# A change to a kernel

A Trainium2 kernel in Tile for eight cores. Each change is traced through the code before it is run; then its result is given, and at the end why.

## The inputs

From the reference program:

~~~python
D_MODEL = 1024
BATCH = 1
SEQ = 512
DEPTH = 1
HEAD_DIM = 64
NSA_HEADS = 6
NSA_KV_HEADS = 2
NSA_GROUP = NSA_HEADS // NSA_KV_HEADS
CMP_BLOCK = 32
CMP_STRIDE = 16
CMP_HIDDEN = 256
SLC_BLOCK = 64
SLC_TOPN = 8
WIN = 512
NSA_QB = 64
FORCE_SCORE = 1e9
DIL_PAIRS = ((128, 1), (512, 4), (2048, 16))
DIL_HPG = 2
DIL_HEADS = DIL_HPG * len(DIL_PAIRS)
DIL_QB = 128
HG_HEADS = 4
HG_DIM = 64
HG_CHUNK = 64
LB_TINY = 1e-30
D_FF = 4 * D_MODEL
PLE_DIM = 256
EPS = 1e-6
NEG = -1e30
NSA_Q_W = NSA_HEADS * HEAD_DIM
NSA_KV_W = NSA_KV_HEADS * HEAD_DIM
DIL_W = DIL_HEADS * HEAD_DIM
HG_W = HG_HEADS * HG_DIM
IN_WIDTHS = (NSA_Q_W,) + (NSA_KV_W,) * 6 + (3 * NSA_HEADS,) + (DIL_W,) * 3 + (HG_W,) * 4
IN_TOTAL = sum(IN_WIDTHS)
MIX_W = NSA_Q_W + DIL_W + HG_W
kernel_name = 'hybrid_nsa_dilated_hgrn2_parallel'
_drawn_inputs = setup_float32
def setup_float32(seed: int = 0) -> dict:
    key = jax.random.key(0)
    ks = jax.random.split(key, 18)
    f32 = jnp.float32
    def nrm(k, shape, fan_in):
        return jax.random.normal(k, shape, f32) * (fan_in ** -0.5)
    def gain(k, shape):
        return 1.0 + 0.05 * jax.random.normal(k, shape, f32)
    return {
        'x': jax.random.normal(ks[0], (BATCH, SEQ, D_MODEL), f32),
        'p': jax.random.normal(ks[1], (DEPTH, BATCH, SEQ, PLE_DIM), f32),
        'w_in': nrm(ks[2], (DEPTH, D_MODEL, IN_TOTAL), D_MODEL),
        'w_out': nrm(ks[3], (DEPTH, MIX_W, D_MODEL), MIX_W),
        'cmp_pos': 0.02 * jax.random.normal(ks[4], (DEPTH, 2, CMP_BLOCK, HEAD_DIM), f32),
        'cmp_w1': nrm(ks[5], (DEPTH, 2, CMP_BLOCK * HEAD_DIM, CMP_HIDDEN), CMP_BLOCK * HEAD_DIM),
        'cmp_w2': nrm(ks[6], (DEPTH, 2, CMP_HIDDEN, HEAD_DIM), CMP_HIDDEN),
        'hg_lb': 0.1 * jax.random.normal(ks[7], (DEPTH, HG_W), f32),
        'g_pre_mix': gain(ks[8], (DEPTH, D_MODEL)),
        'g_post_mix': gain(ks[9], (DEPTH, D_MODEL)),
        'g_pre_mlp': gain(ks[10], (DEPTH, D_MODEL)),
        'g_post_mlp': gain(ks[11], (DEPTH, D_MODEL)),
        'w_up': nrm(ks[12], (DEPTH, D_MODEL, D_FF), D_MODEL),
        'w_down': nrm(ks[13], (DEPTH, D_FF, D_MODEL), D_FF),
        'g_ple': gain(ks[14], (DEPTH, D_MODEL)),
        'w_ple_gate': nrm(ks[15], (DEPTH, D_MODEL, D_MODEL), D_MODEL),
        'w_ple_proj': nrm(ks[16], (DEPTH, PLE_DIM, D_MODEL), PLE_DIM),
    }
def setup_float32(seed=0):
    import zlib
    import numpy as np
    out = dict(_drawn_inputs(seed))
    spreads = {}
    factors = {'cmp_pos': 6.727, 'g_ple': 23.925}
    for name, (base, spread) in spreads.items():
        noise = np.random.default_rng([zlib.crc32(name.encode()), seed]).standard_normal(out[name].shape)
        drawn = base * np.exp(spread * noise) if base else spread * noise
        out[name] = jnp.asarray(drawn.astype(out[name].dtype))
    for name, factor in factors.items():
        out[name] = (out[name] * factor).astype(out[name].dtype)
    return out
def setup_inputs():
    return {k: jnp.asarray(v).astype(jnp.bfloat16) for k, v in setup_float32(0).items()}
~~~

## The kernel

This version passes the check below. Parts that the changes do not touch are left out, as marked.

~~~python
import ml_dtypes
import numpy as np
import concourse.bass as bass
from concourse import mybir
BF = mybir.dt.bfloat16
F32 = mybir.dt.float32
ALU = mybir.AluOpType
ACT = mybir.ActivationFunctionType
AX = mybir.AxisListType
G8 = [list(range(8))]
EPS = 1e-6
BIG = 1e30
NQ, NKC, NKS, NVS, NGATE = 0, 384, 640, 768, 1152
DQ, DK, DV, HQ, HF, HI, HGG = 1170, 1554, 1938, 2322, 2578, 2834, 3090
def input_shard_spec():
    eight = ("core_a", "core_b", "hbm")
    return {
        "p": (None, None, eight, None),
        "w_up": (None, None, eight),
        "w_down": (None, eight, None),
    }
def _tables():
# ... lines 23 to 65 left out
    const = np.concatenate([np.eye(128), np.full((128, 128), 1.0 / 1024), np.kron(np.eye(2), np.full((64, 64), 1.0 / 64))], 1).astype(bf)
    return nsa, small, dil, msk.reshape(128, 448).astype(bf), sh, const
def kernel(tc, ins, outs):
    nc = tc.nc
    V, S, P, T = nc.vector, nc.scalar, nc.gpsimd, nc.tensor
# ... lines 71 to 82 left out
    hgn = pid // 2
    with (
        tc.sbuf_pool(name="sb", bufs=1) as sb,
        tc.sbuf_pool(name="wk", bufs=2) as wk,
        tc.psum_pool(name="ps", bufs=1) as psp,
    ):
        S.preload_act_table_set("natural_log_exp_and_others")
        early_cm = tc.sbuf_pool(name="early", bufs=1)
        early = early_cm.__enter__()
        def ps(name, dt=F32, tag="n"):
            return psp.tile([128, 2048 // (4 if dt == F32 else 2)], dt, name=name, tag=tag, bufs={"n": 2, "t": 1, "o": 1, "c": 1, "d": 1, "h": 2}[tag])
        persist = {"const", "wup", "wdn", "eps", "send", "recvt", "gT", "xr", "pph", "gs", "xO", "whg", "wpp", "pT",
                   "wo8", "pin", "xo", "wgt", "gl"}
        cur = [early]
        def tl(shape, name, dt=BF):
            return (sb if name in persist else cur[0]).tile(shape, dt, name=name)
        def ld(out, in_, eng=None):
            (eng or nc.sync).dma_start(out=out, in_=in_)
        W = ins["w_in"][0].rearrange("(k p) c -> p k c", p=128)
        x = tl([128, 4, 1024], "x")
        xin = ins["x"][0].rearrange("(t p) d -> p t d", p=128)
        gbc = tl([128, 1024], "gbc")
        const = tl([128, 384], "const")
        gl = tl([56, 128], "gl")
        ld(x[:, 0, :], xin[:, 0, :])
        ld(gbc[:], ins["g_pre_mix"][0:1, :].to_broadcast([128, 1024]), S)
        ld(x[:, 1, :], xin[:, 1, :])
        ld(const[:], t_const[:, :], S)
        ld(x[:, 2, :], xin[:, 2, :])
        ld(x[:, 3, :], xin[:, 3, :], S)
        ident = const[:, 0:128]
        ones1k = const[:, 128:256]
        ones64 = const[:, 256:384]
        small = tl([128, 100], "small", F32)
# ... lines 117 to 128 left out
        dilm = tl([128, 768], "dilm", F32)
        xo = tl([64, 1024], "xo")
        pin = tl([64, 256], "pin")
        whg = tl([128, 8, 256], "whg")
        wo8 = tl([128, 8, 1024], "wo8")
        wup = tl([128, 8, 512], "wup")
        wdn = tl([128, 4, 1024], "wdn")
        wpp = tl([128, 2, 1024], "wpp")
        wgt = tl([128, 8, 1024], "wgt")
        wo = ins["w_out"][0]
        ld(wV[:, :, 0:64], W[:, :, bass.ds(NVS + kv * 64 + br * 256, 64)])
        ld(wV[:, :, 64:128], W[:, :, bass.ds(HI + hgn * 64, 64)])
# ... lines 141 to 148 left out
        for gi, nm_ in enumerate(["g_pre_mix", "g_post_mix", "g_pre_mlp", "g_post_mlp", "g_ple"]):
# ... lines 150 to 174 left out
        eps = tl([128, 1], "eps", F32)
# ... lines 176 to 196 left out
        zz = tl([128, 512], "zz")
        V.memset(zz[:], 0.0)
        def warm(n, src, tag):
            pw = ps("pw", tag=tag)
            for _ in range(n):
                T.matmul(pw[:], zz[:, 0:128], src, start=True, stop=True)
# ... lines 203 to 210 left out
        def x_s(t):
            junk = wk.tile([128, 1024], BF, name="junk", tag="junk")
            S.activation(junk[:], x[:, t, :], ACT.Square, accum_out=ssq[:, t:t + 1])
            S.activation(rs0[:, t:t + 1], ssq[:, t:t + 1], ACT.Ln, bias=eps[:], scale=1.0 / 1024)
            S.activation(rs0[:, t:t + 1], rs0[:, t:t + 1], ACT.Exp, scale=-0.5)
        def x_g(t):
            xgs[t] = wk.tile([128, 1024], BF, name="xg", tag="xg")
            V.tensor_tensor(xgs[t][:], x[:, t, :], gbc[:], ALU.mult)
        def x_n(t):
            xns[t] = wk.tile([128, 1024], BF, name="xn", tag="xn")
            V.tensor_scalar(xns[t][:], xgs[t][:], rs0[:, t:t + 1], None, ALU.mult)
        def x_t(t):
            pt = ps("pt", BF, "n")
            for k in range(8):
                T.transpose(pt[:, 128 * k:128 * k + 128], xns[t][:, 128 * k:128 * k + 128], ident)
            (S.copy if t == 2 else V.tensor_copy)(xT[:, :, 128 * t:128 * t + 128], pt[:].rearrange("p (k t) -> p k t", k=8))
        vt = tl([128, 4, 192], "vt")
        PV = {}
        def x_v(t):
            if t % 2 == 0:
                PV[0] = ps("pv", tag="d")
            pv = PV[0]
            for k in range(8):
                T.matmul(pv[:, 192 * (t % 2):192 * (t % 2) + 192], xT[:, k, 128 * t:128 * t + 128], wV[:, k, 0:192], start=(k == 0), stop=(k == 7))
            if t % 2 == 1:
                S.copy(vt[:, t - 1:t + 1, :].rearrange("p t f -> p (t f)"), pv[:, 0:384])
        with tc.manual_schedule(engines={mybir.EngineType.Activation, mybir.EngineType.DVE}):
            x_s(0), x_g(0), x_s(1), x_g(1), x_n(0), x_s(2), x_n(1), x_g(2), x_t(0), x_s(3), x_g(3), x_n(2), x_t(1), x_n(3), x_t(2), x_t(3)
        x_v(0), x_v(1), x_v(2), x_v(3)
# ... lines 240 to 248 left out
        P.tensor_copy(xC[:].rearrange("p k (c a) -> p (k c) a", a=16),
                      xH[:].rearrange("p k (c w a) -> p (k c) w a", w=2, a=16)[:, :, bass.ds(br, 1), :].rearrange("p k w a -> p k (w a)"))
        xO = tl([128, 8, 64], "xO")
        P.tensor_copy(xO[:], xT[:, :, bass.ds(pid * 64, 64)])
        gT = tl([128, 56], "gT")
        def gain(i, a=0, b=8):
            return gT[:, 8 * i + a:8 * i + b].unsqueeze(2).to_broadcast([128, b - a, 64])
        def proj(out, w, xx):
            for k in range(8):
                T.matmul(out, w(k), xx(k), start=(k == 0), stop=(k == 7))
        def late_loads():
            P.tensor_copy(wo8[0:1, 1, 0:1], A['kca'][0:1, 0, 0:1])
            P.tensor_copy(wo8[0:1, 3, 0:1], A['kca'][0:1, 0, 0:1])
            P.tensor_copy(wo8[64:65, 3, 0:1], A['kca'][0:1, 0, 0:1])
            P.tensor_copy(wo8[0:1, 5, 0:1], A['kca'][0:1, 0, 0:1])
            P.tensor_copy(wo8[64:65, 5, 0:1], A['kca'][0:1, 0, 0:1])
            P.tensor_copy(wo8[0:1, 7, 0:1], A['kca'][0:1, 0, 0:1])
            ld(wo8[:, 1, :], wo[192 * 1:192 * 1 + 128, :])
            ld(wo8[0:64, 2 + 1, :], wo[192 * 1 + 128:192 * 1 + 192, :])
            ld(wo8[64:128, 2 + 1, :], wo[640 + 64 * 1:704 + 64 * 1, :])
            ld(wo8[0:64, 4 + 1, :], wo[384 + 64 * 1:448 + 64 * 1, :])
            ld(wo8[64:128, 4 + 1, :], wo[512 + 64 * 1:576 + 64 * 1, :])
            ld(wo8[:, 6 + 1, :], wo[768 + 128 * 1:896 + 128 * 1, :])
        A = {}
        def cmp_a():
            pgl = ps("pgl", BF, "c")
            T.transpose(pgl[:, 0:56], gl[:], ident[0:56, 0:56])
            V.tensor_copy(gT[:], pgl[:, 0:56])
            pc = ps("pc", tag="c")
            proj(pc[:], lambda k: wcmp[:, k, :], lambda k: xT[:, k, :])
            yield
            S.copy(kcs[0:64, 0, :], pc[0:64, :])
            S.copy(kcs[64:128, 0, 0:511], pc[0:64, 1:512])
            S.copy(kcs[0:64, 1, :], pc[64:128, :])
            S.copy(kcs[64:128, 1, 0:511], pc[64:128, 1:512])
            yield
            ph = ps("ph", tag="c")
            for lp in range(16):
                T.matmul(ph[0:64, 62:63], w1s[:, lp, :], gT[:, 40 + lp:41 + lp], start=(lp == 0), stop=(lp == 15))
            for lp in range(16):
                T.matmul(ph[0:64, 0:62].rearrange("p (h n) -> p h n", h=2), w1s[:, lp, :],
                         kcs[:, :, 2 * lp:2 * lp + 16 * 30 + 1:16], start=(lp == 0), stop=(lp == 15))
            yield
            pb = tl([64, 1], "pb", F32)
            V.tensor_copy(pb[:], ph[0:64, 62:63])
            z = tl([64, 62], "z", F32)
            V.tensor_scalar(z[:], ph[0:64, 0:62], pb[:], None, ALU.add)
            ze = tl([64, 62], "ze", F32)
            S.activation(ze[:], z[:], ACT.Exp, scale=-1.0)
            yield
            V.tensor_scalar(ze[:], ze[:], 1e30, 1.0, ALU.min, ALU.add)
            V.reciprocal(ze[:], ze[:])
            hid = tl([64, 62], "hid")
            V.tensor_tensor(hid[:], z[:], ze[:], ALU.mult)
            yield
            pk = ps("pk", tag="c")
            T.matmul(pk[0:64, 0:62], w2s[:], hid[:], start=True, stop=True)
            V.tensor_copy(kcp[:, :, 0:31].rearrange("p (k r) n -> p k r n", k=2), pk[0:64, 0:62].rearrange("p (k n) -> p k n", k=2).unsqueeze(2).to_broadcast([64, 2, 4, 31]))
            kca = tl([64, 8, 32], "kca")
            with tc.collective(replica_groups=G8, shared_outs=[kca[:]], sems=1) as cc:
                (recv,) = cc.sems
                cc.remote_dma_broadcast_einops(kca[:], kcp[:], remote_sem=recv, rearrange="R p S f -> S p R f")
                cc.wait_inc(recv, 16, acquire=[kca[:]])
            A["kca"] = kca
            late_loads()
        def cmp_b():
            kca, qC = A["kca"], A["qC"]
            yield
            pcs = ps("pcs", tag="c")
            for h in range(3):
                for r in range(4):
                    T.matmul(pcs[:, 31 * h:31 * h + 31], qC[:, h, :], kca[:, r, 0:31], start=(r == 0), stop=(r == 3))
            for r in range(4):
                T.matmul(pcs[0:31, 96:160], kca[:, 4 + r, 0:31], ident[0:64, 0:64], start=(r == 0), stop=(r == 3))
            cs_ = tl([128, 3, 31], "cs_", F32)
            V.tensor_tensor(cs_[:].rearrange("p h n -> p (h n)"), pcs[:, 0:93], small[:, 0:93], ALU.add)
            vc = tl([31, 64], "vc")
            V.tensor_copy(vc[:], pcs[0:31, 96:160])
            cmx = tl([128, 3], "cmx", F32)
            V.tensor_reduce(cmx[:], cs_[:], AX.X, ALU.max)
            V.tensor_tensor(cs_[:], cs_[:], cmx[:].unsqueeze(2).to_broadcast([128, 3, 31]), ALU.subtract)
            cp = tl([128, 3, 31], "cp", F32)
            S.activation(cp[:], cs_[:], ACT.Exp)
            yield
            cden = tl([128, 3], "cden", F32)
            V.tensor_reduce(cden[:], cp[:], AX.X, ALU.add)
            V.reciprocal(cden[:], cden[:])
            V.tensor_tensor(cden[:], cden[:], A["gv"][:], ALU.mult)
            cpb = tl([128, 3, 32], "cpb")
            V.tensor_tensor(cpb[:, :, 0:31], cp[:], cden[:].unsqueeze(2).to_broadcast([128, 3, 31]), ALU.mult)
            yield
            pct = ps("pct", BF, "c")
            for h in range(3):
                T.transpose(pct[0:31, 128 * h:128 * h + 128], cpb[:, h, 0:31], ident)
            cpT = tl([31, 384], "cpT")
            V.tensor_copy(cpT[:], pct[0:31, 0:384])
            yield
            pco = ps("pco", tag="c")
            T.matmul(pco[0:64, 0:128], vc[:], cpT[:, 0:128], start=True, stop=True)
            T.matmul(pco[64:128, 0:128], vc[:], cpT[:, 128:256], start=True, stop=True)
            T.matmul(pco[0:64, 128:256], vc[:], cpT[:, 256:384], start=True, stop=True)
            S.copy(send[:, :, 64:80], pco[:, 0:128].rearrange("p (s a) -> p s a", a=16))
            V.tensor_copy(send[0:64, :, 80:96], pco[0:64, 128:256].rearrange("p (s a) -> p s a", a=16))
        kT = tl([64, 512], "kT")
        k0T = tl([64, 512], "k0T")
        qT = tl([64, 3, 256], "qT")
        def nsa_q():
            pq = ps("pq")
            proj(pq[:, 0:256], lambda k: wq[:, k, 0:128], lambda k: xH[:, k, :])
            proj(pq[0:64, 256:512], lambda k: wq[:, k, 128:192], lambda k: xH[:, k, :])
            yield
# ... lines 360 to 388 left out
        U = {}
        def nsa_s(u):
# ... lines 391 to 394 left out
            ss = wk.tile([128, 512], F32, name="ss", tag="ss", bufs=3)
            mx = wk.tile([128, 1], F32, name="mx", tag="mx", bufs=6)
            V.tensor_tensor_reduce(ss[:, 0:nk], pS[:, 0:nk], nm[:, h, off:off + nk], 1.0, -3e38, ALU.add, ALU.max, mx[:])
            nmx = wk.tile([128, 1], F32, name="nmx", tag="nmx", bufs=6)
            V.tensor_scalar(nmx[:], mx[:], -1.0, None, ALU.mult)
            pr = wk.tile([128, 512], BF, name="pr", tag="pr", bufs=4)
            den = wk.tile([128, 1], F32, name="den", tag="den", bufs=6)
            S.activation(pr[:, 0:nk], ss[:, 0:nk], ACT.Exp, bias=nmx[:], accum_out=den[:])
            U[u] = (pr, den)
        def nsa_n(u):
            i, h = units[u]
            nk = 256 * (i + 1)
            pr, den = U[u]
            V.reciprocal(den[:], den[:])
            dg = wk.tile([128, 128], BF, name="dg", tag="dg", bufs=3)
            V.tensor_scalar(dg[:], ident, den[:], A["gsel"][:, i, h:h + 1], ALU.mult, ALU.mult)
            U[u] = (pr, dg)
        def nsa_t(u):
            i, h = units[u]
            nk = 256 * (i + 1)
            pr, dg = U[u]
            ptp = ps("ptp", tag="t")
            for kt in range(nk // 128):
                T.matmul(ptp[:, 128 * kt:128 * kt + 128], pr[:, 128 * kt:128 * kt + 128], dg[:], start=True, stop=True)
            prT = wk.tile([128, 512], BF, name="prT", tag="prT", bufs=4)
            S.copy(prT[:, 0:nk], ptp[:, 0:nk])
            U[u] = prT
        def nsa_pv(u):
            i, h = units[u]
            nk = 256 * (i + 1)
            if "oab" not in A:
                A["oab"] = ps("oab", tag="o")
            oab = A["oab"]
            od = oab[64 * h:64 * h + 64, 128 * i:128 * i + 128] if h < 2 else oab[0:64, 256 + 128 * i:384 + 128 * i]
            for kt in range(nk // 128):
                T.matmul(od, vt[:, kt, 0:64], U[u][:, 128 * kt:128 * kt + 128], start=(kt == 0), stop=(kt == nk // 128 - 1))
# ... lines 431 to 510 left out
        def hg_b():
# ... lines 512 to 524 left out
            for b in range(4):
# ... lines 526 to 531 left out
                else:
                    pac = wk.tile([128, 448], BF, name="pac", tag="pac")
# ... lines 534 to 549 left out
        def dil():
# ... lines 551 to 564 left out
            pS0 = ps("pS0", tag="d")
            T.matmul(pS0[:], dq[:, 0, :], k0T[:], start=True, stop=True)
            V.tensor_tensor_reduce(sd[:, 0:512], pS0[:], dilm[:, 0:512], 1.0, -3e38, ALU.add, ALU.max, dm[:, 0:1])
            yield
            pS1 = ps("pS1", tag="d")
            for g in range(2):
                T.matmul(pS1[:, 128 * g:128 * g + 128], dq[:, 1 + g, :], dk[:, g, :], start=True, stop=True)
            segs = [(0, 512), (512, 640), (640, 768)]
            for g, (a, e) in enumerate(segs[1:]):
                V.tensor_tensor_reduce(sd[:, a:e], pS1[:, 128 * g:128 * g + 128], dilm[:, a:e], 1.0, -3e38, ALU.add, ALU.max, dm[:, g + 1:g + 2])
            yield "pdv"
            pdv = ps("pdv", tag="d")
            proj(pdv[:, 0:128], lambda k: xD[:, k, :], lambda k: wV[:, k, 192:320])
            dv = tl([128, 2, 64], "dv")
            S.copy(dv[:].rearrange("p a b -> p (a b)"), pdv[:, 0:128])
            ndm = tl([128, 1], "ndm", F32)
            V.tensor_reduce(ndm[:], dm[:, 0:3], AX.X, ALU.max, negate=True)
            dden = tl([128, 1], "dden", F32)
            dp = tl([128, 768], "dp")
            S.activation(dp[:], sd[:], ACT.Exp, bias=ndm[:], accum_out=dden[:])
            yield
            V.reciprocal(dden[:], dden[:])
            V.tensor_scalar(dp[:], dp[:], dden[:], None, ALU.mult)
            yield
            pdt = ps("pdt", BF, "d")
            for i in range(6):
                T.transpose(pdt[:, 128 * i:128 * i + 128], dp[:, 128 * i:128 * i + 128], ident)
            dpT = tl([128, 768], "dpT")
            S.copy(dpT[:, 0:384], pdt[:, 0:384])
            V.tensor_copy(dpT[:, 384:768], pdt[:, 384:768])
            yield
            pdo = ps("pdo", tag="d")
            for kt in range(4):
                T.matmul(pdo[0:64, 0:128], vt[:, kt, 128:192], dpT[:, 128 * kt:128 * kt + 128], start=(kt == 0), stop=(kt == 3))
            T.matmul(pdo[64:128, 0:128], dv[:, 0, :], dpT[:, 512:640], start=True, stop=True)
            T.matmul(pdo[64:128, 128:256], dv[:, 1, :], dpT[:, 640:768], start=True, stop=True)
            S.copy(send[:, :, 96:112], pdo[:, 0:128].rearrange("p (s a) -> p s a", a=16))
            V.tensor_copy(send[64:128, :, 80:96], pdo[64:128, 128:256].rearrange("p (s a) -> p s a", a=16))
        xr = tl([128, 8, 64], "xr")
        pT = tl([128, 2, 64], "pT")
        pph = tl([128, 512], "pph", F32)
        gs = tl([128, 128], "gs", F32)
        def own():
            yield
            pxo = ps("pxo", BF, "t")
            for k in range(8):
                T.transpose(pxo[:, 64 * k:64 * k + 64], xo[:, 128 * k:128 * k + 128], ident[0:64, 0:64])
            S.copy(xr[:].rearrange("p k t -> p (k t)"), pxo[:, 0:512])
            ppt = ps("ppt", BF, "t")
            for k in range(2):
                T.transpose(ppt[:, 64 * k:64 * k + 64], pin[:, 128 * k:128 * k + 128], ident[0:64, 0:64])
            S.copy(pT[:].rearrange("p k t -> p (k t)"), ppt[:, 0:128])
            ppp = ps("ppp")
            for m in range(8):
                for k in range(2):
                    T.matmul(ppp[:, 64 * m:64 * m + 64], wpp[:, k, 128 * m:128 * m + 128], pT[:, k, :], start=(k == 0), stop=(k == 1))
            S.mul(pph[:], ppp[:], 0.5)
            pgg = ps("pgg")
            for n in range(2):
                proj(pgg[:, 64 * n:64 * n + 64], lambda k: whg[:, k, 128 * n:128 * n + 128], lambda k: xO[:, k, :])
            S.activation(gs[:], pgg[:, 0:128], ACT.Exp, scale=-1.0)
            V.tensor_scalar(gs[:], gs[:], 1e18, 1.0, ALU.min, ALU.add)
            S.activation(gs[:], gs[:], ACT.Ln)
            S.activation(gs[:], gs[:], ACT.Exp, scale=-1.0)
            V.tensor_tensor(gs[:], gs[:], pgg[:, 0:128], ALU.mult)
        def run(*gens):
            gens = list(gens)
            while gens:
                for g in list(gens):
                    try:
                        next(g)
                    except StopIteration:
                        gens.remove(g)
        def chain(*fs):
            for f in fs:
                yield from f()
# ... lines 641 to 648 left out
        G = {"o": own(), "d": dil(), "h": hg_b(), "c": cmp_b(), "n": ng}
        with tc.manual_schedule(engines={mybir.EngineType.PE}):
            for s in "ddhnnhdnhdnnhhccdnnhhddnnnhdchcchho":
                next(G[s], None)
            run(G["o"])
        for s in G:
            run(G[s])
        recvt = tl([128, 8, 176], "recvt")
        with tc.collective(replica_groups=G8, shared_outs=[recvt[:]], sems=1) as cc:
            (rsem,) = cc.sems
            cc.remote_dma_broadcast_einops(recvt[:], send[:], remote_sem=rsem, rearrange="R p S f -> S p R f")
            cc.wait_inc(rsem, 16, acquire=[recvt[:]])
        early_cm.__exit__(None, None, None)
        late_cm = tc.sbuf_pool(name="late", bufs=1, reuse_waits="tile")
        cur[0] = late_cm.__enter__()
        hnA = tl([128, 8, 512], "hnA")
        def gated(dst, src, dep):
            P.tensor_copy(dst[0:1, 0, 0:1], dep)
            ld(dst[:], src)
        gated(wup, ins["w_up"][0].rearrange("(k p) c -> p k c", p=128), recvt[0:1, 0, 0:1])
        gated(wdn, ins["w_down"][0].rearrange("(k p) c -> p k c", p=128), recvt[0:1, 0, 0:1])
        hs4 = tl([128, 2, 64], "hs4", F32)
        V.tensor_reduce(hs4[:], recvt[:].rearrange("p (q r) f -> p q f r", q=2)[:, :, 112:176, :], AX.X, ALU.add)
        hsq = tl([128, 128], "hsq")
        hsf = hs4[:].rearrange("p n t -> p (n t)")
        S.activation(hsq[:], hsf, ACT.Square)
        rv = recvt[:].rearrange("p (k b h) f -> p k b h f", k=2, b=2)
        oT = tl([128, 2, 2, 32], "oT")
        oX = tl([128, 2, 64], "oX")
        oXn = oX[0:64].rearrange("p k (h a) -> p k h a", h=2)
        for (dst, pr_, c0, c1) in ((oT[:], 128, 0, 64), (oXn, 64, 32, 80)):
            V.tensor_tensor(dst, rv[0:pr_, :, 0, :, c0:c0 + 32], rv[0:pr_, :, 1, :, c0:c0 + 32], ALU.add)
            for k in range(2):
                dk_ = dst[:, k].rearrange("p h (b a) -> p h b a", b=2)
                V.tensor_tensor(dk_, dk_, rv[0:pr_, k, :, :, c1:c1 + 16].rearrange("p b h a -> p h b a"), ALU.add)
        oD = tl([128, 2, 16, 4], "oD")
        dvw = recvt[:].rearrange("p (h j) f -> p h j f", h=2)
        for h in range(2):
            P.tensor_copy(oD[:, h], dvw[:, h, :, 96:112].rearrange("p j a -> p a j"))
            P.tensor_copy(oX[64:128, h, :].rearrange("p (a j) -> p a j", j=4), dvw[64:128, h, :, 80:96].rearrange("p j a -> p a j"))
        phn = ps("phn", tag="c")
        T.matmul(phn[:, 0:128], ones64, hsq[:], start=True, stop=True)
        hr = tl([128, 128], "hr", F32)
        S.activation(hr[:], phn[:, 0:128], ACT.Ln, bias=eps[:])
        S.activation(hr[:], hr[:], ACT.Exp, scale=-0.5)
        V.tensor_tensor(hsf, hsf, gs[:], ALU.mult)
        oH = tl([128, 2, 64], "oH")
        V.tensor_tensor(oH[:].rearrange("p n t -> p (n t)"), hsf, hr[:], ALU.mult)
        tiles = []
        for k in range(2):
            tiles.append((k, oT[:, k].rearrange("p h a -> p (h a)")))
        for k in range(2):
            tiles.append((2 + k, oX[:, k, :]))
        for k in range(2):
            tiles.append((4 + k, oD[:, k].rearrange("p a j -> p (a j)")))
        for k in range(2):
            tiles.append((6 + k, oH[:, k, :]))
        pm = ps("pm")
        for m in range(8):
            for i, (wi, o) in enumerate(tiles):
                T.matmul(pm[:, 64 * m:64 * m + 64], wo8[:, wi, 128 * m:128 * m + 128], o, start=(i == 0), stop=(i == 7))
        def rstd_of(src, nm_):
            sq = tl([128, 512], nm_ + "sq")
            S.activation(sq[:], src, ACT.Square)
            pn = ps("pn", tag="c")
            for k in range(8):
                T.matmul(pn[:, 0:64], ones1k, sq[:, 64 * k:64 * k + 64], start=(k == 0), stop=(k == 7))
            r = tl([128, 64], nm_ + "r", F32)
            S.activation(r[:], pn[:, 0:64], ACT.Ln, bias=eps[:])
            S.activation(r[:], r[:], ACT.Exp, scale=-0.5)
            return r[:].unsqueeze(1).to_broadcast([128, 8, 64])
        def v3(ap):
            return ap.rearrange("p (k t) -> p k t", k=8)
        def post_norm(pm_, gi, res, nm_):
            r = rstd_of(pm_[:], nm_)
            a = tl([128, 512], nm_ + "a", F32)
            V.tensor_tensor(v3(a[:]), v3(pm_[:]), gain(gi), ALU.mult)
            V.tensor_tensor(v3(a[:]), v3(a[:]), r, ALU.mult)
            h = tl([128, 512], nm_ + "h", F32)
            V.tensor_tensor(h[:], a[:], res, ALU.add)
            return h
        def pre_norm(h, gi, nm_):
            r = rstd_of(h[:], nm_)
            a = tl([128, 512], nm_ + "a", F32)
            V.tensor_tensor(v3(a[:]), v3(h[:]), gain(gi), ALU.mult)
            o = tl([128, 512], nm_ + "o")
            V.tensor_tensor(v3(o[:]), v3(a[:]), r, ALU.mult)
            return o
        h1 = post_norm(pm, 1, xr[:].rearrange("p k t -> p (k t)"), "n1")
        hn = pre_norm(h1, 2, "n2")
        with tc.collective(replica_groups=G8, shared_outs=[hnA[:]], sems=1) as cc:
            (rsem,) = cc.sems
            cc.remote_dma_broadcast_einops(hnA[:], hn[:], remote_sem=rsem, repeat="R p f -> S p R f")
            cc.wait_inc(rsem, 16, acquire=[hnA[:]])
        gated(wgt, ins["w_ple_gate"][0].rearrange("(k p) c -> p k c", p=128), hnA[0:1, 0, 0:1])
        u = tl([128, 4, 512], "u")
        for m in range(4):
            pu = ps("pu", tag="nnhh"[m])
            for k in range(8):
                T.matmul(pu[:].rearrange("p (r t) -> p r t", r=8), wup[:, k, 128 * m:128 * m + 128],
                         hnA[:, :, 64 * k:64 * k + 64], start=(k == 0), stop=(k == 7))
            ru = wk.tile([128, 512], F32, name="ru", tag="ru")
            S.activation(ru[:], pu[:], ACT.Relu)
            V.tensor_tensor(u[:, m, :], ru[:], ru[:], ALU.mult)
        ys = tl([128, 8, 512], "ys")
        for m in range(8):
            py = ps("py", tag="tnnh"[m % 4])
            for k in range(4):
                T.matmul(py[:], wdn[:, k, 128 * m:128 * m + 128], u[:, k, :], start=(k == 0), stop=(k == 3))
            dst = ys[:, :, 64 * m:64 * m + 64]
            src = py[:].rearrange("p (s t) -> p s t", s=8)
            if m % 2 == 0:
                S.copy(dst, src)
            else:
                V.tensor_copy(dst, src)
        yr = tl([128, 8, 512], "yr")
        with tc.collective(replica_groups=G8, shared_outs=[yr[:]], sems=1) as cc:
            (rsem,) = cc.sems
            cc.remote_dma_broadcast_einops(yr[:], ys[:], remote_sem=rsem, rearrange="R p S f -> S p R f")
            cc.wait_inc(rsem, 16, acquire=[yr[:]])
        pys = ps("pys", tag="o")
        for r in range(8):
            T.matmul(pys[:], ident, yr[:, r, :], start=(r == 0), stop=(r == 7))
        h2 = post_norm(pys, 3, h1[:], "n3")
        hg2 = pre_norm(h2, 4, "n4")
        hp = tl([128, 512], "hp", F32)
        P.tensor_tensor(hp[:], h2[:], pph[:], ALU.add)
        pz = ps("pz")
        for m in range(8):
            for k in range(8):
                T.matmul(pz[:, 64 * m:64 * m + 64], wgt[:, k, 128 * m:128 * m + 128], hg2[:, 64 * k:64 * k + 64],
                         start=(k == 0), stop=(k == 7))
        th = tl([128, 512], "th", F32)
        S.activation(th[:], pz[:], ACT.Tanh, scale=0.5)
        V.tensor_tensor(th[:], th[:], pph[:], ALU.mult)
        ob = tl([128, 512], "ob")
        V.tensor_tensor(ob[:], th[:], hp[:], ALU.add)
        pot = ps("pot", BF, "t")
        for m in range(8):
            T.transpose(pot[0:64, 128 * m:128 * m + 128], ob[:, 64 * m:64 * m + 64], ident)
        of = tl([64, 1024], "of")
        S.copy(of[:, 0:512], pot[0:64, 0:512])
        V.tensor_copy(of[:, 512:1024], pot[0:64, 512:1024])
        oA = tl([64, 8, 1024], "oA")
        with tc.collective(replica_groups=G8, shared_outs=[oA[:]], sems=1) as cc:
            (rsem,) = cc.sems
            cc.remote_dma_broadcast_einops(oA[:], of[:], remote_sem=rsem, repeat="R p f -> S p R f")
            cc.wait_inc(rsem, 16, acquire=[oA[:]])
        nc.sync.dma_start(out=outs[0][0].rearrange("(r t) d -> t r d", t=64), in_=oA[:])
        late_cm.__exit__(None, None, None)
~~~

## The check

Each version is built for the chip and then run in the instruction-level simulator with its race detector on. The run must end, and the outputs must be finite and agree with the reference within bounds. A version can fail by a data race, a semaphore race, a deadlock, NaN or inf, wrong values, a read of memory that it has not written, or a refusal by the build. The simulator fills memory that was never written with NaN and refuses most reads of bytes that still belong to an earlier tile. Tile gives a tile its slot at its first write; tiles of one tag take their slots in the order in which the code first writes them, while other ready work may be reordered; a deadlock over slots is found when the kernel is built.

## Change 1, to the kernel above

~~~diff
--- before.py
+++ after.py
@@ -92,7 +92,7 @@
         def ps(name, dt=F32, tag="n"):
             return psp.tile([128, 2048 // (4 if dt == F32 else 2)], dt, name=name, tag=tag, bufs={"n": 2, "t": 1, "o": 1, "c": 1, "d": 1, "h": 2}[tag])
         persist = {"const", "wup", "wdn", "eps", "send", "recvt", "gT", "xr", "pph", "gs", "xO", "whg", "wpp", "pT",
-                   "wo8", "pin", "xo", "wgt", "gl"}
+                   "wo8", "xg2", "zz", "g12", "g34", "pin", "xo", "wgt", "gl"}
         cur = [early]
         def tl(shape, name, dt=BF):
             return (sb if name in persist else cur[0]).tile(shape, dt, name=name)
@@ -270,6 +270,9 @@
             ld(wo8[64:128, 4 + 1, :], wo[512 + 64 * 1:576 + 64 * 1, :])
             ld(wo8[:, 6 + 1, :], wo[768 + 128 * 1:896 + 128 * 1, :])
         A = {}
+        def late_up():
+            P.tensor_copy(wup[0:1, 0, 0:1], A["kca"][0:1, 0, 0:1])
+            ld(wup[:], ins["w_up"][0].rearrange("(k p) c -> p k c", p=128))
         def cmp_a():
             pgl = ps("pgl", BF, "c")
             T.transpose(pgl[:, 0:56], gl[:], ident[0:56, 0:56])
@@ -311,6 +314,7 @@
                 cc.wait_inc(recv, 16, acquire=[kca[:]])
             A["kca"] = kca
             late_loads()
+            late_up()
         def cmp_b():
             kca, qC = A["kca"], A["qC"]
             yield
@@ -601,15 +605,29 @@
             S.copy(send[:, :, 96:112], pdo[:, 0:128].rearrange("p (s a) -> p s a", a=16))
             V.tensor_copy(send[64:128, :, 80:96], pdo[64:128, 128:256].rearrange("p (s a) -> p s a", a=16))
         xr = tl([128, 8, 64], "xr")
+        g12 = tl([128, 8], "g12", F32)
+        g34 = tl([128, 8], "g34", F32)
+        xg2 = tl([128, 8, 64], "xg2", F32)
         pT = tl([128, 2, 64], "pT")
         pph = tl([128, 512], "pph", F32)
         gs = tl([128, 128], "gs", F32)
         def own():
             yield
+            pgg = ps("pgg")
+            for n in range(2):
+                proj(pgg[:, 64 * n:64 * n + 64], lambda k: whg[:, k, 128 * n:128 * n + 128], lambda k: xO[:, k, :])
+            S.activation(gs[:], pgg[:, 0:128], ACT.Exp, scale=-1.0)
+            V.tensor_scalar(gs[:], gs[:], 1e18, 1.0, ALU.min, ALU.add)
+            S.activation(gs[:], gs[:], ACT.Ln)
+            S.activation(gs[:], gs[:], ACT.Exp, scale=-1.0)
+            V.tensor_tensor(gs[:], gs[:], pgg[:, 0:128], ALU.mult)
             pxo = ps("pxo", BF, "t")
             for k in range(8):
                 T.transpose(pxo[:, 64 * k:64 * k + 64], xo[:, 128 * k:128 * k + 128], ident[0:64, 0:64])
             S.copy(xr[:].rearrange("p k t -> p (k t)"), pxo[:, 0:512])
+            V.tensor_tensor(g12[:], gT[:, 8:16], gT[:, 16:24], ALU.mult)
+            V.tensor_tensor(g34[:], gT[:, 24:32], gT[:, 32:40], ALU.mult)
+            P.tensor_tensor(xg2[:], xr[:], gain(2), ALU.mult)
             ppt = ps("ppt", BF, "t")
             for k in range(2):
                 T.transpose(ppt[:, 64 * k:64 * k + 64], pin[:, 128 * k:128 * k + 128], ident[0:64, 0:64])
@@ -619,14 +637,6 @@
                 for k in range(2):
                     T.matmul(ppp[:, 64 * m:64 * m + 64], wpp[:, k, 128 * m:128 * m + 128], pT[:, k, :], start=(k == 0), stop=(k == 1))
             S.mul(pph[:], ppp[:], 0.5)
-            pgg = ps("pgg")
-            for n in range(2):
-                proj(pgg[:, 64 * n:64 * n + 64], lambda k: whg[:, k, 128 * n:128 * n + 128], lambda k: xO[:, k, :])
-            S.activation(gs[:], pgg[:, 0:128], ACT.Exp, scale=-1.0)
-            V.tensor_scalar(gs[:], gs[:], 1e18, 1.0, ALU.min, ALU.add)
-            S.activation(gs[:], gs[:], ACT.Ln)
-            S.activation(gs[:], gs[:], ACT.Exp, scale=-1.0)
-            V.tensor_tensor(gs[:], gs[:], pgg[:, 0:128], ALU.mult)
         def run(*gens):
             gens = list(gens)
             while gens:
@@ -661,12 +671,10 @@
         early_cm.__exit__(None, None, None)
         late_cm = tc.sbuf_pool(name="late", bufs=1, reuse_waits="tile")
         cur[0] = late_cm.__enter__()
-        hnA = tl([128, 8, 512], "hnA")
         def gated(dst, src, dep):
             P.tensor_copy(dst[0:1, 0, 0:1], dep)
             ld(dst[:], src)
-        gated(wup, ins["w_up"][0].rearrange("(k p) c -> p k c", p=128), recvt[0:1, 0, 0:1])
-        gated(wdn, ins["w_down"][0].rearrange("(k p) c -> p k c", p=128), recvt[0:1, 0, 0:1])
+        gated(wgt, ins["w_ple_gate"][0].rearrange("(k p) c -> p k c", p=128), recvt[0:1, 0, 0:1])
         hs4 = tl([128, 2, 64], "hs4", F32)
         V.tensor_reduce(hs4[:], recvt[:].rearrange("p (q r) f -> p q f r", q=2)[:, :, 112:176, :], AX.X, ALU.add)
         hsq = tl([128, 128], "hsq")
@@ -694,105 +702,151 @@
         V.tensor_tensor(hsf, hsf, gs[:], ALU.mult)
         oH = tl([128, 2, 64], "oH")
         V.tensor_tensor(oH[:].rearrange("p n t -> p (n t)"), hsf, hr[:], ALU.mult)
-        tiles = []
-        for k in range(2):
-            tiles.append((k, oT[:, k].rearrange("p h a -> p (h a)")))
-        for k in range(2):
-            tiles.append((2 + k, oX[:, k, :]))
-        for k in range(2):
-            tiles.append((4 + k, oD[:, k].rearrange("p a j -> p (a j)")))
-        for k in range(2):
-            tiles.append((6 + k, oH[:, k, :]))
         pm = ps("pm")
-        for m in range(8):
+        T.matmul(pm[:], zz[:, 0:128], zz[:], start=True, stop=False)
+        tiles = [(0, oT[:, 0].rearrange("p h a -> p (h a)")), (1, oT[:, 1].rearrange("p h a -> p (h a)"))]
+        tiles += [(2, oX[:, 0, :]), (3, oX[:, 1, :])]
+        tiles += [(4, oD[:, 0].rearrange("p a j -> p (a j)")), (5, oD[:, 1].rearrange("p a j -> p (a j)"))]
+        tiles += [(6, oH[:, 0, :]), (7, oH[:, 1, :])]
+        with tc.manual_schedule(engines={mybir.EngineType.PE}):
             for i, (wi, o) in enumerate(tiles):
-                T.matmul(pm[:, 64 * m:64 * m + 64], wo8[:, wi, 128 * m:128 * m + 128], o, start=(i == 0), stop=(i == 7))
-        def rstd_of(src, nm_):
+                for m in range(8):
+                    T.matmul(pm[:, 64 * m:64 * m + 64], wo8[:, wi, 128 * m:128 * m + 128], o, start=False, stop=(i == 7 and m == 7))
+        def v3(ap):
+            return ap.rearrange("p (k t) -> p k t", t=64)
+        def bc(ap, n=8):
+            return ap.unsqueeze(1).to_broadcast([128, n, 64])
+        def gb(g, a=0, n=8):
+            return g[:, a:a + n].unsqueeze(2).to_broadcast([128, n, 64])
+        def sumsq(parts, nm_):
             sq = tl([128, 512], nm_ + "sq")
-            S.activation(sq[:], src, ACT.Square)
             pn = ps("pn", tag="c")
-            for k in range(8):
-                T.matmul(pn[:, 0:64], ones1k, sq[:, 64 * k:64 * k + 64], start=(k == 0), stop=(k == 7))
-            r = tl([128, 64], nm_ + "r", F32)
-            S.activation(r[:], pn[:, 0:64], ACT.Ln, bias=eps[:])
-            S.activation(r[:], r[:], ACT.Exp, scale=-0.5)
-            return r[:].unsqueeze(1).to_broadcast([128, 8, 64])
-        def v3(ap):
-            return ap.rearrange("p (k t) -> p k t", k=8)
-        def post_norm(pm_, gi, res, nm_):
-            r = rstd_of(pm_[:], nm_)
-            a = tl([128, 512], nm_ + "a", F32)
-            V.tensor_tensor(v3(a[:]), v3(pm_[:]), gain(gi), ALU.mult)
-            V.tensor_tensor(v3(a[:]), v3(a[:]), r, ALU.mult)
-            h = tl([128, 512], nm_ + "h", F32)
-            V.tensor_tensor(h[:], a[:], res, ALU.add)
-            return h
-        def pre_norm(h, gi, nm_):
-            r = rstd_of(h[:], nm_)
-            a = tl([128, 512], nm_ + "a", F32)
-            V.tensor_tensor(v3(a[:]), v3(h[:]), gain(gi), ALU.mult)
-            o = tl([128, 512], nm_ + "o")
-            V.tensor_tensor(v3(o[:]), v3(a[:]), r, ALU.mult)
-            return o
-        h1 = post_norm(pm, 1, xr[:].rearrange("p k t -> p (k t)"), "n1")
-        hn = pre_norm(h1, 2, "n2")
-        with tc.collective(replica_groups=G8, shared_outs=[hnA[:]], sems=1) as cc:
-            (rsem,) = cc.sems
-            cc.remote_dma_broadcast_einops(hnA[:], hn[:], remote_sem=rsem, repeat="R p f -> S p R f")
-            cc.wait_inc(rsem, 16, acquire=[hnA[:]])
-        gated(wgt, ins["w_ple_gate"][0].rearrange("(k p) c -> p k c", p=128), hnA[0:1, 0, 0:1])
-        u = tl([128, 4, 512], "u")
-        for m in range(4):
-            pu = ps("pu", tag="nnhh"[m])
-            for k in range(8):
-                T.matmul(pu[:].rearrange("p (r t) -> p r t", r=8), wup[:, k, 128 * m:128 * m + 128],
-                         hnA[:, :, 64 * k:64 * k + 64], start=(k == 0), stop=(k == 7))
-            ru = wk.tile([128, 512], F32, name="ru", tag="ru")
-            S.activation(ru[:], pu[:], ACT.Relu)
-            V.tensor_tensor(u[:, m, :], ru[:], ru[:], ALU.mult)
-        ys = tl([128, 8, 512], "ys")
-        for m in range(8):
-            py = ps("py", tag="tnnh"[m % 4])
-            for k in range(4):
-                T.matmul(py[:], wdn[:, k, 128 * m:128 * m + 128], u[:, k, :], start=(k == 0), stop=(k == 3))
-            dst = ys[:, :, 64 * m:64 * m + 64]
-            src = py[:].rearrange("p (s t) -> p s t", s=8)
-            if m % 2 == 0:
-                S.copy(dst, src)
-            else:
-                V.tensor_copy(dst, src)
-        yr = tl([128, 8, 512], "yr")
-        with tc.collective(replica_groups=G8, shared_outs=[yr[:]], sems=1) as cc:
-            (rsem,) = cc.sems
-            cc.remote_dma_broadcast_einops(yr[:], ys[:], remote_sem=rsem, rearrange="R p S f -> S p R f")
-            cc.wait_inc(rsem, 16, acquire=[yr[:]])
-        pys = ps("pys", tag="o")
-        for r in range(8):
-            T.matmul(pys[:], ident, yr[:, r, :], start=(r == 0), stop=(r == 7))
-        h2 = post_norm(pys, 3, h1[:], "n3")
-        hg2 = pre_norm(h2, 4, "n4")
+            k0 = 0
+            for src in parts:
+                n = src.shape[-1] // 64
+                S.activation(sq[:, 64 * k0:64 * (k0 + n)], src, ACT.Square)
+                for k in range(k0, k0 + n):
+                    T.matmul(pn[:, 0:64], ones1k, sq[:, 64 * k:64 * k + 64], start=(k == 0), stop=(k == 7))
+                k0 += n
+            return pn
+        def small_t(nm_):
+            return tl([128, 64], nm_, F32)
+        pn1 = sumsq([pm[:]], "n1")
+        r1 = small_t("r1")
+        S.activation(r1[:], pn1[:, 0:64], ACT.Ln, bias=eps[:])
+        S.activation(r1[:], r1[:], ACT.Exp, scale=-0.5)
+        a12 = tl([128, 512], "a12", F32)
+        V.tensor_tensor(v3(a12[:]), v3(pm[:]), gb(g12), ALU.mult)
+        hn = tl([128, 512], "hn")
+        hnAs = [tl([128, 8, 256], "hnA%d" % q) for q in range(2)]
+        for q in range(2):
+            c = slice(256 * q, 256 * q + 256)
+            V.tensor_tensor(v3(a12[:, c]), v3(a12[:, c]), bc(r1[:], 4), ALU.mult)
+            V.tensor_tensor(v3(hn[:, c]), v3(a12[:, c]), xg2[:, 4 * q:4 * q + 4, :], ALU.add)
+            with tc.collective(replica_groups=G8, shared_outs=[hnAs[q][:]], sems=1) as cc:
+                (rsem,) = cc.sems
+                cc.remote_dma_broadcast_einops(hnAs[q][:], hn[:, c], remote_sem=rsem, repeat="R p f -> S p R f")
+                cc.wait_inc(rsem, 16, acquire=[hnAs[q][:]])
+        gated(wdn, ins["w_down"][0].rearrange("(k p) c -> p k c", p=128), hnAs[1][0:1, 0, 0:1])
+        h1 = tl([128, 512], "h1", F32)
+        V.tensor_tensor(v3(h1[:]), v3(pm[:]), gb(gT, 8), ALU.mult)
+        V.tensor_tensor(v3(h1[:]), v3(h1[:]), bc(r1[:]), ALU.mult)
+        V.tensor_tensor(v3(h1[:]), v3(h1[:]), xr[:], ALU.add)
+        hg4 = tl([128, 512], "hg4")
+        V.tensor_tensor(v3(hg4[:]), v3(h1[:]), gb(gT, 32), ALU.mult)
+        pn2 = sumsq([h1[:]], "n2")
+        l2, r2s, r2q = small_t("l2"), small_t("r2s"), small_t("r2q")
+        S.activation(l2[:], pn2[:, 0:64], ACT.Ln, bias=eps[:])
+        S.activation(r2s[:], l2[:], ACT.Exp, scale=-1.0)
+        S.activation(r2q[:], l2[:], ACT.Exp, scale=-2.0)
         hp = tl([128, 512], "hp", F32)
-        P.tensor_tensor(hp[:], h2[:], pph[:], ALU.add)
-        pz = ps("pz")
+        P.tensor_tensor(hp[:], h1[:], pph[:], ALU.add)
+        p1 = ps("p1")
         for m in range(8):
             for k in range(8):
-                T.matmul(pz[:, 64 * m:64 * m + 64], wgt[:, k, 128 * m:128 * m + 128], hg2[:, 64 * k:64 * k + 64],
-                         start=(k == 0), stop=(k == 7))
+                T.matmul(p1[:, 64 * m:64 * m + 64], wgt[:, k, 128 * m:128 * m + 128], hg4[:, 64 * k:64 * k + 64], start=(k == 0), stop=(k == 7))
+        z1 = tl([128, 512], "z1", F32)
+        S.copy(z1[:], p1[:])
+        u = tl([128, 4, 512], "u")
+        pus = [ps("pu", tag="nnhh"[m]) for m in range(4)]
+        with tc.manual_schedule(engines={mybir.EngineType.PE}):
+            for q in range(2):
+                for m in range(4):
+                    for k in range(4):
+                        T.matmul(pus[m][:].rearrange("p (r t) -> p r t", r=8), wup[:, 4 * q + k, 128 * m:128 * m + 128],
+                                 hnAs[q][:, :, 64 * k:64 * k + 64], start=(q == 0 and k == 0), stop=(q == 1 and k == 3))
+        for m in range(4):
+            ru = wk.tile([128, 512], F32, name="ru", tag="ru")
+            S.activation(ru[:], pus[m][:], ACT.Relu)
+            V.tensor_tensor(u[:, m, :], ru[:], ru[:], ALU.mult)
+        yrs = []
+        for q in range(2):
+            ys = tl([128, 8, 256], "ys%d" % q)
+            for mm in range(4):
+                m = 4 * q + mm
+                py = ps("py", tag="todtodto"[m])
+                for k in range(4):
+                    T.matmul(py[:], wdn[:, k, 128 * m:128 * m + 128], u[:, k, :], start=(k == 0), stop=(k == 3))
+                dst = ys[:, :, 64 * mm:64 * mm + 64]
+                src = py[:].rearrange("p (s t) -> p s t", s=8)
+                (S.copy if mm % 2 == 0 else V.tensor_copy)(dst, src)
+            yr = tl([128, 8, 256], "yr%d" % q)
+            with tc.collective(replica_groups=G8, shared_outs=[yr[:]], sems=1) as cc:
+                (rsem,) = cc.sems
+                cc.remote_dma_broadcast_einops(yr[:], ys[:], remote_sem=rsem, rearrange="R p S f -> S p R f")
+                cc.wait_inc(rsem, 16, acquire=[yr[:]])
+            yrs.append(yr)
+        warm(6, ys[:, 0:2, :], "d")
+        p2 = ps("p2")
+        T.matmul(p2[:], zz[:, 0:128], zz[:], start=True, stop=False)
+        yg = tl([128, 512], "yg")
+        y3 = tl([128, 512], "y3", F32)
+        pyss = []
+        for q in range(2):
+            pys = ps("pys", tag="h")
+            for r in range(8):
+                T.matmul(pys[:, 0:256], ident, yrs[q][:, r, :], start=(r == 0), stop=(r == 7))
+            pyss.append(pys)
+            V.tensor_tensor(v3(yg[:, 256 * q:256 * q + 256]), v3(pys[:, 0:256]), gb(g34, 4 * q, 4), ALU.mult)
+            for k in range(4 * q, 4 * q + 4):
+                for m in range(8):
+                    T.matmul(p2[:, 64 * m:64 * m + 64], wgt[:, k, 128 * m:128 * m + 128], yg[:, 64 * k:64 * k + 64], start=False, stop=(k == 7 and m == 7))
+            V.tensor_tensor(v3(y3[:, 256 * q:256 * q + 256]), v3(pys[:, 0:256]), gb(gT, 24 + 4 * q, 4), ALU.mult)
+        pn3 = sumsq([pyss[0][:, 0:256], pyss[1][:, 0:256]], "n3")
+        r3 = small_t("r3")
+        V.tensor_tensor(r3[:], pn3[:, 0:64], r2q[:], ALU.mult)
+        S.activation(r3[:], r3[:], ACT.Ln, bias=eps[:])
+        S.activation(r3[:], r3[:], ACT.Exp, scale=-0.5)
+        V.tensor_tensor(r3[:], r3[:], r2s[:], ALU.mult)
+        V.tensor_tensor(v3(y3[:]), v3(y3[:]), bc(r3[:]), ALU.mult)
+        h2 = tl([128, 512], "h2", F32)
+        V.tensor_tensor(h2[:], y3[:], h1[:], ALU.add)
+        pn4 = sumsq([h2[:]], "n4")
+        r4 = small_t("r4")
+        S.activation(r4[:], pn4[:, 0:64], ACT.Ln, bias=eps[:])
+        S.activation(r4[:], r4[:], ACT.Exp, scale=-0.5)
+        P.tensor_tensor(hp[:], hp[:], y3[:], ALU.add)
+        z = tl([128, 512], "z_", F32)
+        V.tensor_tensor(v3(z[:]), v3(p2[:]), bc(r3[:]), ALU.mult)
+        V.tensor_tensor(z[:], z[:], z1[:], ALU.add)
+        ob = tl([128, 512], "ob")
         th = tl([128, 512], "th", F32)
-        S.activation(th[:], pz[:], ACT.Tanh, scale=0.5)
-        V.tensor_tensor(th[:], th[:], pph[:], ALU.mult)
-        ob = tl([128, 512], "ob")
-        V.tensor_tensor(ob[:], th[:], hp[:], ALU.add)
-        pot = ps("pot", BF, "t")
-        for m in range(8):
-            T.transpose(pot[0:64, 128 * m:128 * m + 128], ob[:, 64 * m:64 * m + 64], ident)
-        of = tl([64, 1024], "of")
-        S.copy(of[:, 0:512], pot[0:64, 0:512])
-        V.tensor_copy(of[:, 512:1024], pot[0:64, 512:1024])
-        oA = tl([64, 8, 1024], "oA")
-        with tc.collective(replica_groups=G8, shared_outs=[oA[:]], sems=1) as cc:
-            (rsem,) = cc.sems
-            cc.remote_dma_broadcast_einops(oA[:], of[:], remote_sem=rsem, repeat="R p f -> S p R f")
-            cc.wait_inc(rsem, 16, acquire=[oA[:]])
-        nc.sync.dma_start(out=outs[0][0].rearrange("(r t) d -> t r d", t=64), in_=oA[:])
+        oAs = [tl([64, 8, 512], "oA%d" % q) for q in range(2)]
+        outv = outs[0][0].rearrange("(r t) d -> t r d", t=64)
+        for q in range(2):
+            c = slice(256 * q, 256 * q + 256)
+            V.tensor_tensor(v3(z[:, c]), v3(z[:, c]), bc(r4[:], 4), ALU.mult)
+            S.activation(th[:, c], z[:, c], ACT.Tanh, scale=0.5)
+            V.tensor_tensor(th[:, c], th[:, c], pph[:, c], ALU.mult)
+            V.tensor_tensor(ob[:, c], th[:, c], hp[:, c], ALU.add)
+            pot = ps("pot", BF, "td"[q])
+            for m in range(4):
+                T.transpose(pot[0:64, 128 * m:128 * m + 128], ob[:, 256 * q + 64 * m:256 * q + 64 * m + 64], ident)
+            of = tl([64, 512], "of%d" % q)
+            S.copy(of[:], pot[0:64, 0:512])
+            with tc.collective(replica_groups=G8, shared_outs=[oAs[q][:]], sems=1) as cc:
+                (rsem,) = cc.sems
+                cc.remote_dma_broadcast_einops(oAs[q][:], of[:], remote_sem=rsem, repeat="R p f -> S p R f")
+                cc.wait_inc(rsem, 16, acquire=[oAs[q][:]])
+            nc.sync.dma_start(out=outv[:, :, 512 * q:512 * q + 512], in_=oAs[q][:])
         late_cm.__exit__(None, None, None)
~~~

### Trace

1. The hunks in order.
- `persist` gains `xg2`, `zz`, `g12`, `g34`: pool `sb` instead of `early`.
- `late_up` is new and is called at the end of `cmp_a`: one Pool element write into `wup`, then its load.
- `own`: `pgg` and the `gs` chain move to the front; `g12`, `g34` and `xg2` are computed (PSUM tags n, t).
- After the `recvt` exchange: `hnA` goes; `wgt` is gated on `recvt`, and `wup` is no longer loaded there.
- `pm` (n) is zeroed by a matmul and then accumulated tile by tile.
- The norms are rewritten; `hn`, `ys`/`yr` and `of`/`oA` are each sent in two halves (six collectives for three).
- `p1`, `p2` (n), `pus` (n n h h), `py` (t o d), `pys` (h), `pw` (d), `pn` (c) and `pot` (t, d) are the PSUM tiles.

2. `late_up`. Does anything read `wup` before it is loaded, or is the gate unwritten? `P.tensor_copy(wup[0:1, 0, 0:1], A["kca"][0:1, 0, 0:1])` stands after `A["kca"] = kca`, and `kca` is acquired by `cc.wait_inc(recv, 16, acquire=[kca[:]])`. The load then overwrites that element in a tracked write after write. The first printed reader is the `pus` loop. `wup` is in `sb`, so the exit of `early` does not free it.

3. `own`. `pgg` reads `whg` and `xO`, both loaded or copied earlier. `g12` reads `gT[:, 8:16]` and `gT[:, 16:24]`, `g34` reads 24:32 and 32:40; `gT` is written by `V.tensor_copy(gT[:], pgl[:, 0:56])` in `cmp_a`. `xg2` is `[128,8,64]`; `xr` and `gain(2)` have that shape and lie in SBUF, so the Pool operand rule (no PSUM) holds. `xr` is written by `S.copy` just before.
The n order becomes `pgg`, `ppp` instead of the reverse. PE is held to code order here: `pgg` is released by the DVE product with `gs`, `ppp` by `S.mul`; neither needs a later PE instruction. The t tiles `pxo`, `ppt` are each freed by an ACT copy. No cycle arises.

4. The zeroing of `pm`. `T.matmul(pm[:], zz[:, 0:128], zz[:], start=True, stop=False)` writes 512 fp32 columns, a full bank, on 128 partitions. The Trainium skill's PSUM page states that a first matmul clears the bits of the bank and sets those of what it writes; a later one without the flag adds where the bit is set. Trip i=0, m=0 adds to 0 in columns 0:64; i=3, m=4 adds in 256:320; i=7, m=7 adds in 448:512 with `stop=True`. All eight tiles thus sum. Does it matter that columns 0:448 never see a stop of their own? The same page says the last flag has no observable effect on the chip and that a synchronised read may happen mid-group. `zz` is zeroed by `V.memset` and persists, so no earlier tile's bytes are read.

5. The algebra of the norms. With r1 the reciprocal rms of `pm`, `hn = pm*g1*g2*r1 + x*g2 = h1*g2`, which lacks r2. Relu squared makes the MLP output y' = y/r2². `l2` is ln(mean h1² + eps), so `r2s` = r2² and `r2q` = r2⁴. `pn3*r2q` is mean(y²), `+eps` comes in the Ln bias, and `r3` is finally multiplied by `r2s`; `y3 = y'*g3*r3` is the correct post-norm. Then `z = r4*(p2*r3 + z1)`, with `p2` from `y'*g3*g4` and `z1` from `h1*g4`: equal to the gate matrix on `h2*g4*r4`. `hp` holds h1 + pph + y3, and `th*pph + hp` gives h2 + pph(1+tanh). The result agrees; splitting the gate product into two bf16 operands changes rounding only. `g_ple` is large, so gate errors grow, but the former `hg2` was bf16 at the same scale.

6. Shapes of the halves. `a12[:, c]` is 256 wide; `v3` with t=64 gives 4x64, matched by `bc(r1[:], 4)` and `xg2[:, 4*q:4*q + 4, :]`. `hnAs[q]` is `[128,8,256]`, and the einops `R p f -> S p R f` fits `hn[:, c]`. In `pus`, q=0, k=0 takes `wup` row block 0 with columns 0:64 of half 0; q=1, k=3 takes block 7 with 192:256. Only q=0, k=0 starts and only q=1, k=3 stops; each m has its own bank.
For `ys`, m = 4q+mm lands at 64mm; `pys[:, 0:256]` sums eight sources, and `gb(g34, 4 * q, 4)` takes the matching gains. `of` gets four transposes of 128 columns, stored at 512q. All indices agree. In every DVE instruction at most one tensor input is in PSUM.

7. PSUM slots. n has two: `pm`, `p1`, `pu0`, `pu1`, `p2` follow `pgg`, `ppp`. `pu0` waits for the last read of `pm` (the first `h1` product); `pu1` waits for `S.copy(z1[:], p1[:])`. Can `p1` be stuck behind `pu0` on PE? The `p1` matmuls are written first, need `hg4` and `wgt` only, and are not behind `pus`. `p2` waits for a Relu of `pu0`. h: `pu2`, `pu3`, then `pys` twice, both held until `sumsq` of `n3`; no third h tile is asked for. c: `phn`, `pn1` to `pn4`, each read by ACT or DVE before the next. d: `py` m=2, m=5, `pw`, `pot`; `pw` has no reader and is freed after its matmuls. No cycle over slots.
ACT and DVE both read `pm` (Square, then `a12`); the collision warning applies to two readers of one bank, and Tile orders same-bank pairs.

8. `warm(6, ys[:, 0:2, :], "d")`. `ys` is the q=1 tile, `[128,8,256]`, written in full by four copies. The operand is `[128,2,256]`, 512 contiguous elements, against `pw[:]` of 512. The element counts agree and the bank limit is kept; the ranks differ, and the Trainium skill does not say whether a builder check compares ranks. Every other printed matmul matches ranks, so a refusal here stays possible. The value is zero and `pw` is not used.

9. Collectives. Each has its own `sems=1` and `wait_inc(..., 16, ...)`. Order on all cores is hn0, hn1, yr0, yr1, oA0, oA1. Does a core need a later exchange to make an earlier send? `hn` half 1 depends only on `a12`, `r1` and `xg2`; `ys0` depends on both hn halves; `wdn` is gated on `hnAs[1]`, and its first use is `ys0`. No inversion. Second-half writes to `hn` touch columns that the first send does not read. `oA0`, `yr0` and `ys0` have names of their own, so no slot is reused under an outstanding transfer.

10. Space and remaining engines. `sb` grows by about 3 KiB while `early` loses the 1 KiB of `zz`; in `late` the exchange buffers keep their totals (8, 8, 8 and 16 KiB). `hp` is updated in place on Pool after `y3` is scaled; both are tracked tiles. `_tables`, `dil`, `nsa` and `hg` parts are partly left out and are not judged.

11. Weighing. No certain fault was met. The riskiest accesses are the accumulation onto `pm`, closed by the full-bank zero matmul with `start=True`, and the rank of the `warm` operand, which no printed line settles. The forecast is that this version passes, with a builder refusal as the next likeliest outcome.

Verdict before the run: it passes the check (chance of passing: 73 in 100).

### Result

The version passed the check.

## Why change 1 passed

A near version deadlocked:

~~~text
concourse.bass_interp.DeadlockException: Deadlock detected!
Core 0, ins I-1029, BassTilePoolBoundary (release boundary of pool early) from kernel.py::671 deadlocked waiting for instruction I-1368, InstMatmult from kernel.py::202 to complete in instruction I-1029
Core 0, ins I-1029, BassTilePoolBoundary (release boundary of pool early) from kernel.py::671 deadlocked waiting for instruction I-1370, InstMatmult from kernel.py::202 to complete in instruction I-1029
Core 0, ins I-1029, BassTilePoolBoundary (release boundary of pool early) from kernel.py::671 deadlocked waiting for instruction I-1375, InstMatmult from kernel.py::802 to complete in instruction I-1029
[cut]
~~~

From that version to this one:

~~~diff
--- before.py
+++ after.py
@@ -93,5 +93,5 @@
             return psp.tile([128, 2048 // (4 if dt == F32 else 2)], dt, name=name, tag=tag, bufs={"n": 2, "t": 1, "o": 1, "c": 1, "d": 1, "h": 2}[tag])
         persist = {"const", "wup", "wdn", "eps", "send", "recvt", "gT", "xr", "pph", "gs", "xO", "whg", "wpp", "pT",
-                   "wo8", "xg2", "g12", "g34", "pin", "xo", "wgt", "gl"}
+                   "wo8", "xg2", "zz", "g12", "g34", "pin", "xo", "wgt", "gl"}
         cur = [early]
         def tl(shape, name, dt=BF):
@@ -672,5 +672,4 @@
         late_cm = tc.sbuf_pool(name="late", bufs=1, reuse_waits="tile")
         cur[0] = late_cm.__enter__()
-        hnA = tl([128, 8, 512], "hnA")
         def gated(dst, src, dep):
             P.tensor_copy(dst[0:1, 0, 0:1], dep)
@@ -713,5 +712,5 @@
             for i, (wi, o) in enumerate(tiles):
                 for m in range(8):
-                    T.matmul(pm[:, 64 * m:64 * m + 64], wo8[:, wi, 128 * m:128 * m + 128], o, start=False, stop=(i == 7))
+                    T.matmul(pm[:, 64 * m:64 * m + 64], wo8[:, wi, 128 * m:128 * m + 128], o, start=False, stop=(i == 7 and m == 7))
         def v3(ap):
             return ap.rearrange("p (k t) -> p k t", t=64)
@@ -812,5 +811,5 @@
             for k in range(4 * q, 4 * q + 4):
                 for m in range(8):
-                    T.matmul(p2[:, 64 * m:64 * m + 64], wgt[:, k, 128 * m:128 * m + 128], yg[:, 64 * k:64 * k + 64], start=False, stop=(k == 7))
+                    T.matmul(p2[:, 64 * m:64 * m + 64], wgt[:, k, 128 * m:128 * m + 128], yg[:, 64 * k:64 * k + 64], start=False, stop=(k == 7 and m == 7))
             V.tensor_tensor(v3(y3[:, 256 * q:256 * q + 256]), v3(pys[:, 0:256]), gb(gT, 24 + 4 * q, 4), ALU.mult)
         pn3 = sumsq([pyss[0][:, 0:256], pyss[1][:, 0:256]], "n3")
~~~

The version most easily breaks over the lifetime of `zz`. The change adds readers after `early_cm.__exit__(None, None, None)`: the zeroing matmuls of `pm` and `p2`, and `warm(6, ys[:, 0:2, :], "d")`, whose body reads `zz[:, 0:128]`. The line that keeps this right is the `persist` set, which now holds `"zz"`, so `tl` takes the tile from `sb` and not from `early`.

The near version lacks that name. Its message shows the rule: "release boundary of pool early" waits for I-1368 and I-1370, from the matmul line in `warm`, and I-1375, from line 802, which by the line numbers of the diff is the zeroing of `p2`. A pool's release waits for every reader of its tiles. Those matmuls come after the boundary, and those of `warm` also read `ys`, a tile of the `late` pool opened after the release. The boundary waits for them and they stand behind it: a cycle. With `zz` in `sb` the boundary has no such reader.

The two `stop` edits neither add nor remove a reader of `zz`, and the PSUM page states that `last_mm` has no observable effect on hardware. The dropped `hnA` was neither written nor read in the near version. The near version with `"zz"` alone added was not run.

In the kernel before the change, every printed use of `zz` stands before the exit of `early`.

The trace in hindsight. The deciding fact is in steps 1 and 4: `zz` moves to `sb` and "persists". Step 4 uses it only against reading an earlier tile's bytes. The real danger, the release of `early` waiting for later matmuls, is not named, and step 7 looks for cycles over PSUM slots only. Thus the forecast holds with its main reason half stated.

The result settles step 8's doubt: the `[128,2,256]` operand against the two-dimensional `pw[:]` was accepted. It also bears out step 5's algebra within the check's bounds. Step 10 leaves the partly printed functions unjudged.

To carry over. When a change adds a read of an old tile after the exit of its pool, check which pool `tl` gives that tile: the pool's release waits for all its readers, and a reader that itself depends on a tile of a pool opened on those bytes after the release closes a cycle.
